# A change to a kernel

A Trainium2 kernel in Tile for eight cores. Each change is traced through the code before it is run; then its result is given, and at the end why.

## The inputs

From the reference program:

~~~python
D_MODEL = 1024
BATCH = 1
SEQ = 256
DEPTH = 1
ATT_HEADS = 8
ATT_HEAD_DIM = 64
ATT_WIDTH = ATT_HEADS * ATT_HEAD_DIM
MOBA_BLOCK = 256
MOBA_TOPK = 3
MOBA_QCHUNK = 32
HGRN_HEADS = 4
HGRN_EXPAND = 128
HGRN_VDIM = 128
HGRN_KEY_WIDTH = HGRN_HEADS * HGRN_EXPAND
HGRN_WIDTH = HGRN_HEADS * HGRN_VDIM
HGRN_CHUNK = 64
CONV_CH = 512
CONV_WIDTH = 31
N_BRANCH = 3
IN_COLS = 3 * ATT_WIDTH + 2 * HGRN_KEY_WIDTH + 2 * HGRN_WIDTH + 2 * CONV_CH + N_BRANCH * D_MODEL
N_GROUPS = 4
EXPERTS_PER_GROUP = 8
N_EXPERTS = N_GROUPS * EXPERTS_PER_GROUP
EXPERT_TOPK = 2
EXPERT_FF = 512
RMS_EPS = 1e-6
LN_EPS = 1e-5
NEG_INF = -1e30
kernel_name = 'hybrid_moba_hgrn2_conformer_hmoe'
_drawn_inputs = setup_float32
def setup_float32(seed: int = 0) -> dict:
    key = jax.random.key(0)
    ks = jax.random.split(key, 23)
    L, D = DEPTH, D_MODEL
    def nrm(k, shape, scale):
        return jax.random.normal(k, shape, jnp.float32) * scale
    return {
        'x': nrm(ks[0], (BATCH, SEQ, D), 1.0),
        'mix_norm_g': 1.0 + nrm(ks[1], (L, D), 0.02),
        'w_in': nrm(ks[2], (L, D, IN_COLS), D ** -0.5),
        'b_gate': nrm(ks[3], (L, N_BRANCH * D), 0.02),
        'q_norm_g': 1.0 + nrm(ks[4], (L, ATT_HEAD_DIM), 0.02),
        'k_norm_g': 1.0 + nrm(ks[5], (L, ATT_HEAD_DIM), 0.02),
        'lb_logits': nrm(ks[6], (L, HGRN_KEY_WIDTH), 0.1),
        'hgrn_norm_g': 1.0 + nrm(ks[7], (L, HGRN_VDIM), 0.02),
        'conv_w': nrm(ks[8], (L, CONV_WIDTH, CONV_CH), CONV_WIDTH ** -0.5),
        'conv_b': nrm(ks[9], (L, CONV_CH), 0.02),
        'conv_ln_g': 1.0 + nrm(ks[10], (L, CONV_CH), 0.02),
        'conv_ln_b': nrm(ks[11], (L, CONV_CH), 0.02),
        'w_att_o': nrm(ks[12], (L, ATT_WIDTH, D), ATT_WIDTH ** -0.5),
        'w_hgrn_o': nrm(ks[13], (L, HGRN_WIDTH, D), HGRN_WIDTH ** -0.5),
        'w_conv_o': nrm(ks[14], (L, CONV_CH, D), CONV_CH ** -0.5),
        'w_out': nrm(ks[15], (L, D, D), D ** -0.5),
        'ffn_norm_g': 1.0 + nrm(ks[16], (L, D), 0.02),
        'w_coarse': nrm(ks[17], (L, D, N_GROUPS), D ** -0.5),
        'b_coarse': nrm(ks[18], (L, N_GROUPS), 0.01),
        'w_fine': nrm(ks[19], (L, D, N_EXPERTS), D ** -0.5),
        'b_fine': nrm(ks[20], (L, N_EXPERTS), 0.01),
        'w_exp_in': nrm(ks[21], (L, N_EXPERTS, D, 2 * EXPERT_FF), D ** -0.5),
        'w_exp_out': nrm(ks[22], (L, N_EXPERTS, EXPERT_FF, D), EXPERT_FF ** -0.5),
    }
def setup_float32(seed=0):
    import zlib
    import numpy as np
    out = dict(_drawn_inputs(seed))
    spreads = {}
    factors = {'b_gate': 4.704,
     'q_norm_g': 11.907,
     'k_norm_g': 4.374,
     'hgrn_norm_g': 13.369,
     'conv_ln_b': 8.854,
     'b_coarse': 20.581,
     'b_fine': 10.177,
     'conv_b': 3.777,
     'conv_ln_g': 13.346,
     'ffn_norm_g': 4.197}
    for name, (base, spread) in spreads.items():
        noise = np.random.default_rng([zlib.crc32(name.encode()), seed]).standard_normal(out[name].shape)
        drawn = base * np.exp(spread * noise) if base else spread * noise
        out[name] = jnp.asarray(drawn.astype(out[name].dtype))
    for name, factor in factors.items():
        out[name] = (out[name] * factor).astype(out[name].dtype)
    return out
def setup_inputs():
    return {k: jnp.asarray(v).astype(jnp.bfloat16) for k, v in setup_float32(0).items()}
~~~

## The kernel

This version passes the check below.

~~~python
import contextlib
import numpy as np
import ml_dtypes
from concourse import mybir
import concourse.bass as bass
X8 = ("core_a", "core_b", "hbm")
BF = mybir.dt.bfloat16
F16 = mybir.dt.float16
F32 = mybir.dt.float32
I32 = mybir.dt.int32
AF = mybir.ActivationFunctionType
OP = mybir.AluOpType
AX = mybir.AxisListType
G8 = [list(range(8))]
NQ = 4
QI = 128 // NQ
LEV = (64, 32, 16, 8, 4, 2, 1, 128)
def input_shard_spec():
    return {
        "w_exp_in": (None, X8, None, None),
        "w_exp_out": (None, X8, None, None),
        "w_att_o": (None, None, X8),
        "w_hgrn_o": (None, None, X8),
        "w_conv_o": (None, None, X8),
        "conv_w": (None, None, X8),
        "conv_b": (None, X8),
        "conv_ln_g": (None, X8),
        "conv_ln_b": (None, X8),
    }
def _tables():
    t = np.arange(128)
    cols = []
    small = []
    for m in LEV[:7]:
        a = np.zeros((128, 128))
        for tt in range(128):
            b = tt // (2 * m)
            ref = b * 2 * m + m - 1
            if tt % (2 * m) >= m:
                a[ref + 1:tt + 1, tt] = 1
            else:
                a[tt + 1:ref + 1, tt] = 1
        if m >= 32:
            cols.append(a)
        else:
            small.append(sum(a[:, 32 * j:32 * j + 32] for j in range(4)))
    cols.append((t[:, None] > t[None, :]) * 1.0)
    cols.append((t[:, None] <= t[None, :]) * 1.0)
    cols += small
    masks = np.zeros((128, 6, 32))
    s = t % 32
    tt = np.arange(32)
    for i, m in enumerate((16, 8, 4, 2, 1)):
        masks[:, i] = ((s[:, None] // (2 * m) == tt[None] // (2 * m)) & (s[:, None] % (2 * m) < m) & (tt[None] % (2 * m) >= m))
    masks[:, 5] = s[:, None] == tt[None]
    cols.append(masks.reshape(128, 192))
    f16 = np.concatenate(cols, 1).astype(np.float16)
    eye = np.concatenate([np.eye(128), (t[:, None] % 64 == np.arange(64)[None]) * 1.0, np.tile(np.arange(1, 65), (128, 1))], 1).astype(np.float16)
    neg = np.where(t[None, :] > t[:, None], -1e30, 0.0).astype(ml_dtypes.bfloat16)
    return eye, f16, neg
class Ordered:
    def __init__(self, tc, eng):
        self.tc, self.eng, self.on = tc, eng, False
    def __getattr__(self, name):
        f = getattr(self.eng, name)
        def call(*a, **k):
            r = f(*a, **k)
            if self.on:
                self.tc.keep_in_program_order(r)
            return r
        return call
def kernel(tc, ins, outs):
    nc = tc.nc
    out = outs[0]
    V, S, T, P = (Ordered(tc, e) for e in (nc.vector, nc.scalar, nc.tensor, nc.gpsimd))
    def strict(on):
        V.on = S.on = T.on = P.on = on
    teye, tf16, tneg = _tables()
    ceye = nc.inline_tensor(teye, name="ceye")
    c16 = nc.inline_tensor(tf16, name="c16")
    cneg = nc.inline_tensor(tneg, name="cneg")
    sb_cm = tc.sbuf_pool(name="sb", bufs=1)
    ps_cm = tc.psum_pool(name="ps", bufs=7)
    pe_cm = tc.psum_pool(name="pe", bufs=1)
    with sb_cm as sb, ps_cm as ps, pe_cm as pe, contextlib.ExitStack() as stack:
        def bank(dt=F32, n=512, name="bank"):
            return ps.tile([128, n], dt, tag="bank", name=name)
        shared = dict(hq_z="jk0", sqk="jk1", rqk="h0", m0="jk1", m1="cb_z", m2="hg_z", hs="h0", aT="w_B",
                      SBm="cdiag", x2T="gh", x2q="ro", x2t="og", sg="w_ca", fin="w_C", part="xs", yx="E")
        def sbt(shape, dt, name):
            return sb.tile(shape, dt, tag=shared.get(name, name), name=name)
        S.preload_act_table_set("natural_log_exp_and_others")
        eyet = sbt([128, 256], F16, "eyet")
        nc.scalar.dma_start(out=eyet[:], in_=ceye[:, :])
        xs = sbt([128, 2, 1024], BF, "xs")
        for t in range(2):
            nc.sync.dma_start(out=xs[:, t], in_=ins["x"][0, 128 * t:128 * t + 128, :])
        k16 = sbt([128, tf16.shape[1]], F16, "k16")
        nc.sync.dma_start(out=k16[:], in_=c16[:, :])
        wh = sbt([128, 4, 128], BF, "wh")
        nc.sync.dma_start(out=wh[:], in_=ins["w_hgrn_o"][0].rearrange("(r p) n -> p r n", p=128))
        pall = nc.partition_id()
        pid = pv = ppid = pall
        ident = eyet[:, 0:128]
        eye64 = eyet[:, 128:192]
        w = ins["w_in"][0].rearrange("(k p) n -> p k n", p=128)
        wt = {}
        fifo = []
        def ld(out_, in_, depth=3.3):
            shp = list(out_.shape)
            run = shp[-1] * 2
            nb = int(np.prod(shp)) * 2
            us = nb / 330e3 * max(1.0, min(512.0 / run, 2.0))
            d = nc.sync.dma_start(out=out_, in_=in_)
            if us > 0.3:
                tot = us
                for dd, u in reversed(fifo):
                    tot += u
                    if tot > depth:
                        tc.add_manual_dep(d.ins, dd.ins.name, mybir.DependencyInfo(mybir.DependencyClass.Sync, mybir.DependencyReason.DATA), reason="queue depth")
                        break
                fifo.append((d, us))
            return d
        def wload(name, off, width):
            t_ = sbt([128, 8, width], BF, "w_" + name)
            ld(t_[:], w[:, :, bass.ds(off, width)], 5.0)
            wt[name] = t_
        arm = pid // 4
        rot = (pid + 4) % 8
        rowg = sbt([8, 128], BF, "rowg")
        rowc = sbt([16, 128], BF, "rowc")
        rows = sbt([5, 128], BF, "rows")
        rowq = sbt([2, 128], BF, "rowq")
        V.memset(rowc[:], 0.0)
        nc.scalar.dma_start(out=rowg[:], in_=ins["mix_norm_g"][0].rearrange("(k p) -> k p", p=128))
        wcab = sbt([128, 8, 128], BF, "w_ca")
        ld(wcab[:, :, 0:64], w[:, :, bass.ds(pid * 64 + 3584, 64)], 5.0)
        ld(wcab[:, :, 64:128], w[:, :, bass.ds(pid * 64 + 4096, 64)], 5.0)
        wload("A", rot * 128 + 1536 - arm * 1536, 128)
        wload("B", rot * 128 + 1024 - arm * 512, 128)
        wt["D"] = sbt([128, 8, 128], BF, "w_D")
        with tc.If(pid < 4):
            nc.sync.dma_start(out=wt["D"][:], in_=w[:, :, bass.ds(pid * 128 + 3072, 128)])
        wload("C", rot * 128 + 2048 - arm * 1024, 128)
        cpar = sbt([128, 3, 64], BF, "cpar")
        wgt = sbt([128, 8, 3, 128], BF, "w_g")
        wat = sbt([128, 4, 128], BF, "wat")
        wcv = sbt([64, 8, 128], BF, "wcv")
        wout = sbt([128, 8, NQ, QI], BF, "wout")
        wr = sbt([128, 36], BF, "wr")
        brt = sbt([128, 36], BF, "brt")
        for g in range(3):
            ld(wgt[:, :, g, :], w[:, :, bass.ds(pid * 128 + 4608 + 1024 * g, 128)], 5.0)
        for src, dst, n, p in (("w_att_o", wat[:], 4, 128), ("w_conv_o", wcv[:], 8, 64)):
            ld(dst, ins[src][0].rearrange("(r p) n -> p r n", p=p))
        for q in range(NQ):
            ld(wout[:, :, q, :], ins["w_out"][0].rearrange("(k p) n -> p k n", p=128)[:, :, bass.ds(pid * QI + q * 8 * QI, QI)])
        we = sbt([128, 4, 8, 1024], BF, "we")
        wo = sbt([128, 4, 4, 1024], BF, "wo")
        for e in range(4):
            for q in range(NQ):
                for rr in range(2):
                    ld(we[QI * q:QI * q + QI, e, 4 * rr:4 * rr + 4], ins["w_exp_in"][0, e, q * 8 * QI:(q + 1) * 8 * QI, :].rearrange("(r i) n -> i r n", r=8)[:, 4 * rr:4 * rr + 4, :])
        QW = 8 * QI
        for q in range(NQ):
            for hlf in range(2):
                for e in (2 * hlf, 2 * hlf + 1):
                    ld(wo[:, e, :, QW * q:QW * q + QW], ins["w_exp_out"][0, e].rearrange("(f p) n -> p f n", p=128)[:, :, QW * q:QW * q + QW])
        levc = k16[:, 512:672].rearrange("p (l t) -> p l t", l=5)
        masks = k16[:, 672:864].rearrange("p (l t) -> p l t", l=6)
        upto = k16[:, 384:512]
        iota1 = eyet[:, 192:256]
        levf = sbt([128, 5, 128], F16, "levf")
        V.memset(levf[:], 0.0)
        ones16 = sbt([128, 128], F16, "ones16")
        V.memset(ones16[:], 1.0)
        wz = sbt([128, 512], BF, "wz")
        V.memset(wz[:], 0.0)
        wb = bank(name="wb")
        for i in range(8):
            T.matmul(wb[:], lhsT=wz[:, 0:128], rhs=wz[:], start=True, stop=True)
        eps6 = sbt([128, 1], F32, "eps6")
        V.memset(eps6[:], 1e-6)
        eps5 = sbt([128, 1], F32, "eps5")
        V.memset(eps5[:], 1e-5)
        blk = sbt([128, 128], F16, "blk")
        V.memset(blk[:], 0.0)
        V.memset(blk[0:64, 0:64], 1.0)
        V.memset(blk[64:128, 64:128], 1.0)
        ones32 = sbt([128, 1], F32, "ones32")
        V.memset(ones32[:], 1.0)
        P.on = True
        P.dma_start(out=rowc[:, 0:64], in_=ins["conv_w"][0, 0:31:2, :])
        P.dma_start(out=rowc[0:15, 64:128], in_=ins["conv_w"][0, 1:31:2, :])
        for g in range(3):
            n = ("conv_b", "conv_ln_g", "conv_ln_b")[g]
            P.dma_start(out=cpar[:, g, :], in_=ins[n][0:1, :].to_broadcast([128, 64]))
        imk = sbt([128, 8, 128], F16, "imk")
        V.memset(imk[:], 0.0)
        for li, m in enumerate(LEV[:7]):
            P.tensor_copy(imk[:, li].rearrange("p (n two m) -> p n two m", two=2, m=m)[:, :, 0, :], ident.rearrange("p (n two m) -> p n two m", two=2, m=m)[:, :, 0, :])
        P.tensor_copy(imk[:, 7], ident)
        P.dma_start(out=rowq[0:1, :].rearrange("o (a d) -> o a d", a=2), in_=ins["q_norm_g"][0:1, :].unsqueeze(1).to_broadcast([1, 2, 64]))
        P.dma_start(out=rowq[1:2, :].rearrange("o (a d) -> o a d", a=2), in_=ins["k_norm_g"][0:1, :].unsqueeze(1).to_broadcast([1, 2, 64]))
        ub = sbt([128, 288], F16, "ub")
        V.memset(ub[:], 0.0)
        def nosync(a, b):
            tc.add_manual_dep(a.ins, b.ins.name, mybir.DependencyInfo(mybir.DependencyClass.NoSync, mybir.DependencyReason.DATA), reason="order")
        cstg = sbt([128, 2, 8, 6], F32, "cstg")
        aga = sbt([128, 8, 256], F16, "aga")
        agc = sbt([64, 8, 256], F16, "agc")
        mT = sbt([128, 8, 256], F16, "mT")
        lga = sbt([128, 8, 74], F32, "lga")
        Hl = sbt([128, 8, 2, 128], F16, "Hl")
        rsb = sbt([128, NQ, 8, 2 * QI], BF, "rsb")
        fing = sbt([128, NQ, 2, 8, QI], BF, "fing")
        cc = stack.enter_context(tc.collective(replica_groups=G8, shared_outs=[cstg[:], aga[:], agc[:], mT[:], lga[:], Hl[:], rsb[:], fing[:]], sems=6 + 2 * NQ))
        free_sems = list(cc.sems)
        def bcast(out_, in_, **kw):
            recv = free_sems.pop(0)
            inc = cc.remote_dma_broadcast_einops(out_, in_, remote_sem=recv, **kw)
            cc.wait_inc(recv, inc, acquire=[out_])
        def warm(n):
            b = bank(name="wb")
            for i in range(n):
                T.matmul(b[:], lhsT=wz[:, 0:128], rhs=wz[:], start=True, stop=True)
        def rsqrt(dst, src, scale, eps, tmp=None):
            S.activation(tmp, src, AF.Ln, bias=eps[0:tmp.shape[0], :], scale=scale)
            S.activation(dst, tmp, AF.Exp, scale=-0.5)
        pay = sbt([128, 256], F16, "pay")
        payc = sbt([64, 256], F16, "payc")
        yc = sbt([128, 2, 64], F32, "yc")
        cst = sbt([128, 2, 6], F32, "cst")
        ss = sbt([128, 2, 2], F32, "ss")
        jk0 = sbt([128, 1024], BF, "jk0")
        jk1 = sbt([128, 1024], BF, "jk1")
        rs = sbt([128, 2], F32, "rs")
        rst = sbt([128, 2], F32, "rst")
        h0 = sbt([128, 2, 1024], F16, "h0")
        gc = sbt([128, 8], F32, "gc")
        hT = sbt([128, 8, 256], F16, "hT")
        strict(True)
        gcol = bank(name="gcol")
        T.matmul(gcol[:, 0:8], lhsT=rowg[:], rhs=ident[0:8, 0:8], start=True, stop=True)
        for i in range(5):
            T.matmul(wb[:], lhsT=wz[:, 0:128], rhs=wz[:], start=True, stop=True)
        for t in range(2):
            S.activation(jk0[:, t * 512:t * 512 + 512], xs[:, t, 0:512], AF.Square, accum_out=ss[:, t, 0:1])
            V.scalar_tensor_tensor(jk1[:, t * 512:t * 512 + 512], xs[:, t, 512:1024], 1.0, xs[:, t, 512:1024], OP.mult, OP.mult, accum_out=ss[:, t, 1:2])
            V.tensor_tensor(ss[:, t, 0:1], ss[:, t, 0:1], ss[:, t, 1:2], OP.add)
        for t in range(2):
            rsqrt(rs[:, t:t + 1], ss[:, t, 0:1], 1.0 / 1024, eps6, tmp=rst[:, t:t + 1])
        for j in range(4):
            sl = slice(32 * j, 32 * j + 32)
            S.copy(levf[sl, :, sl], levc[sl])
        for t in range(2):
            V.tensor_scalar(h0[:, t], xs[:, t], rs[:, t:t + 1], None, OP.mult)
        V.tensor_copy(gc[:], gcol[:, 0:8])
        for k in range(8):
            b = bank(F16, 1024, "hTp")[:, 0:256]
            for t in range(2):
                T.transpose(b[:, t * 128:t * 128 + 128], h0[:, t, k * 128:k * 128 + 128], ident)
            if k in (0, 2, 3, 5, 6):
                V.tensor_scalar(hT[:, k, :], b, gc[:, k:k + 1], None, OP.mult)
            else:
                S.activation(hT[:, k, :], b, AF.Copy, scale=gc[:, k:k + 1])
        ccol = bank(name="ccol")
        T.matmul(ccol[:, 0:16], lhsT=rowc[:], rhs=ident[0:16, 0:16], start=True, stop=True)
        cw = sbt([128, 16], F32, "cw")
        V.tensor_copy(cw[:], ccol[:, 0:16])
        cdiag = sbt([128, 16, 64], F16, "cdiag")
        P.tensor_tensor(cdiag[:], eye64.unsqueeze(1).to_broadcast([128, 16, 64]), cw[:].unsqueeze(2).to_broadcast([128, 16, 64]), OP.mult)
        kneg = sbt([128, 128], BF, "kneg")
        P.dma_start(out=kneg[:], in_=cneg[:, :])
        P.dma_start(out=rows[4:5, :], in_=ins["hgrn_norm_g"][0:1, :])
        P.dma_start(out=rows[0:3, :], in_=ins["b_gate"][0].rearrange("(g n) -> g n", g=3)[:, bass.ds(ppid * 128, 128)])
        P.dma_start(out=rows[3:4, :].rearrange("o (q i) -> o q i", q=NQ), in_=ins["ffn_norm_g"][0:1].rearrange("o (q s i) -> o q s i", q=NQ, s=8)[:, :, bass.ds(ppid, 1), :].rearrange("o q s i -> o q (s i)"))
        Sm = sbt([128, 384], F16, "Sm")
        P.memset(Sm[:], 0.0)
        cols = sbt([128, 32], F32, "cols")
        qkg = sbt([128, 2], F32, "qkg")
        qg8 = sbt([128, 1], F32, "qg8")
        def params():
            pcol = bank(name="pcol")
            T.matmul(pcol[:, 0:5], lhsT=rows[:], rhs=ident[0:5, 0:5], start=True, stop=True)
            V.tensor_copy(cols[:, 0:5], pcol[:, 0:5])
        def params_qk():
            pcol = bank(name="pcol")
            T.matmul(pcol[:, 0:2], lhsT=rowq[:], rhs=ident[0:2, 0:2], start=True, stop=True)
            V.tensor_copy(qkg[:], pcol[:, 0:2])
            V.tensor_scalar(qg8[:], qkg[:, 0:1], 0.125, None, OP.mult)
        def projT(dst, wtile):
            for k in range(8):
                T.matmul(dst, lhsT=wtile(k), rhs=hT[:, k, :], start=(k == 0), stop=(k == 7), skip_group_check=True)
        def projN(dst3, wtile):
            for t in range(2):
                for k in range(8):
                    T.matmul(dst3[:, t, :], lhsT=hT[:, k, t * 128:t * 128 + 128], rhs=wtile(k), start=(k == 0), stop=(k == 7), skip_group_check=True)
        def softneg(z, name, shape):
            zc = sbt(shape, F32, name + "_z")
            V.tensor_scalar(zc[:], z, -44.0, None, OP.max)
            S.activation(zc[:], zc[:], AF.Exp, scale=-1.0)
            S.activation(zc[:], zc[:], AF.Ln, bias=1.0)
            return zc
        def sigm(z, name, shape):
            L = softneg(z, name, shape)
            S.activation(L[:], L[:], AF.Exp, scale=-1.0)
            return L
        def conv_mm():
            cab = bank(name="cab")[:, 0:256]
            projT(cab, lambda k: wcab[:, k, :])
            zb = sbt([128, 256], F32, "cb_z")
            V.tensor_scalar(zb[64:128, :], cab[64:128, :], -44.0, None, OP.max)
            S.activation(zb[64:128, :], zb[64:128, :], AF.Exp, scale=-1.0)
            S.activation(zb[64:128, :], zb[64:128, :], AF.Ln, bias=1.0)
            S.activation(zb[0:64, :], zb[64:128, :], AF.Exp, scale=-1.0)
            return cab, zb
        def conv_mul(cab, zb):
            V.tensor_tensor(ub[0:64, 30:286], cab[0:64, :], zb[0:64, :], OP.mult)
            V.tensor_copy(ub[64:128, 29:285], ub[0:64, 30:286])
        def conv_taps():
            cv = bank(name="cvb")[:, 0:128].rearrange("p (a c) -> p a c", a=2)
            for t in range(2):
                for i in range(16):
                    T.matmul(cv[:, t, :], lhsT=ub[:, t * 128 + 2 * i:t * 128 + 2 * i + 128], rhs=cdiag[:, i, :], start=(i == 0), stop=(i == 15), skip_group_check=True)
            V.tensor_tensor(yc[:], cv, cpar[:, 0:1, :].to_broadcast([128, 2, 64]), OP.add)
            for t in range(2):
                V.bn_stats(cst[:, t, :], yc[:, t, :])
        mv = sbt([128, 2, 2], F32, "mv")
        rc = sbt([128, 2], F32, "rc")
        rct = sbt([128, 2], F32, "rct")
        yn = sbt([128, 2, 64], F32, "yn")
        yo = sbt([128, 2, 64], F16, "yo")
        def ln_a():
            for t in range(2):
                V.bn_aggr(mv[:, t, :], cstg[:, t].rearrange("p r s -> p (r s)"))
            rsqrt(rc[:], mv[:, :, 1], 1.0, eps5, tmp=rct[:])
        def ln_b():
            for t in range(2):
                V.tensor_scalar(yc[:, t, :], yc[:, t, :], mv[:, t, 0:1], rc[:, t:t + 1], OP.subtract, OP.mult)
            V.tensor_tensor(yn[:], yc[:], cpar[:, 1:2, :].to_broadcast([128, 2, 64]), OP.mult)
            V.tensor_tensor(yn[:], yn[:], cpar[:, 2:3, :].to_broadcast([128, 2, 64]), OP.add)
            yl = sbt([128, 2, 64], F32, "yn_z")
            V.tensor_scalar(yl[:], yn[:], -44.0, None, OP.max)
            return yl
        def ln_c(syn):
            V.tensor_tensor(yo[:], yn[:], syn[:], OP.mult)
            ycp = bank(F16, 1024, "ycp")
            for t in range(2):
                T.transpose(ycp[0:64, t * 128:t * 128 + 128], yo[:, t, :], ident)
            V.tensor_copy(payc[:], ycp[0:64, 0:256])
        ge = sbt([128, 3, 256], F32, "ge")
        def gate_mm(g):
            gb = bank(name="gb")[:, 0:256]
            projT(gb, lambda k: wgt[:, k, g, :])
            return gb
        def gate_mm2(g):
            gb = ebt[:, 256 * g:256 * g + 256]
            projT(gb, lambda k: wgt[:, k, g, :])
            return gb
        def gate_cl(g, gb):
            V.tensor_scalar(ge[:, g, :], gb, cols[:, g:g + 1], -44.0, OP.add, OP.max)
        def gate_act(g):
            S.activation(ge[:, g, :], ge[:, g, :], AF.Exp, scale=-1.0)
            S.activation(ge[:, g, :], ge[:, g, :], AF.Ln, bias=1.0)
            S.activation(ge[:, g, :], ge[:, g, :], AF.Exp, scale=-1.0)
        iv = sbt([128, 2, 128], F16, "iv")
        qa = sbt([128, 2, 128], F16, "qa")
        gh = sbt([128, 256], F32, "gh")
        pr = sbt([128, 2, 384], F16, "pr")
        sm = sbt([128, 4], F32, "sm")
        E = sbt([128, 2, 9, 128], F16, "E")
        qk = sbt([128, 2, 256], F16, "qk")
        L2 = sbt([128, 2, 128], F16, "L2")
        SP = sbt([128, 2, 128], F16, "SP")
        hqz = sbt([128, 256], F32, "hq_z")
        rqk = sbt([128, 512], F32, "rqk")
        ebt = pe.tile([128, 512], F32, name="ebt")
        strict(True)
        with tc.If(pall < 4) as cmp1:
            sc = conv_mm()
            ftok = bank(name="ftok")[:, 0:256].rearrange("p (t n) -> p t n", t=2)
            projN(ftok, lambda k: wt["A"][:, k, :])
            zc = sbt([128, 2, 128], F32, "zc")
            ze = sbt([128, 2, 128], F32, "ze")
            V.tensor_scalar(zc[:], ftok, -44.0, None, OP.max)
            S.activation(ze[:], zc[:], AF.Exp, scale=-1.0)
            conv_mul(*sc)
            S.activation(L2[:], ze[:], AF.Ln, bias=1.0)
            S.activation(ze[:], ze[:], AF.Ln, bias=1.0)
            projT(ebt[:, 0:256], lambda k: wt["B"][:, k, :])
            V.tensor_scalar(hqz[:], ebt[:, 0:256], -44.0, None, OP.max)
            V.tensor_tensor(SP[:], zc[:], ze[:], OP.add)
            S.activation(hqz[:], hqz[:], AF.Exp, scale=-1.0)
            S.activation(hqz[:], hqz[:], AF.Ln, bias=1.0)
            S.activation(hqz[:], hqz[:], AF.Exp, scale=-1.0)
            conv_taps()
        with cmp1.Else():
            sc = conv_mm()
            projT(ebt[:, 0:256], lambda k: wt["A"][:, k, :])
            projT(ebt[:, 256:512], lambda k: wt["B"][:, k, :])
            conv_mul(*sc)
            sqk = sbt([128, 512], BF, "sqk")
            S.activation(sqk[:], ebt[:], AF.Square)
            sqb = bank(name="sqb")
            T.matmul(sqb[:], lhsT=blk[:], rhs=sqk[:], start=True, stop=True)
            conv_taps()
            rsqrt(rqk[:], sqb[:], 1.0 / 64, eps6, tmp=rqk[:])
        bcast(cstg[:], cst[:], repeat="R p h s -> S p h R s")
        P.dma_start(out=brt[:, 0:4], in_=ins["b_coarse"][0:1, :].to_broadcast([128, 4]))
        P.dma_start(out=brt[:, 4:36], in_=ins["b_fine"][0:1, :].to_broadcast([128, 32]))
        for q in range(NQ):
            P.dma_start(out=wr[QI * q:QI * q + QI, 0:4], in_=ins["w_coarse"][0, bass.ds(ppid * QI + q * 8 * QI, QI), :])
            P.dma_start(out=wr[QI * q:QI * q + QI, 4:36], in_=ins["w_fine"][0, bass.ds(ppid * QI + q * 8 * QI, QI), :])
        with tc.If(pall < 4) as cmp2:
            def half(ap, m):
                return ap.rearrange("p h (n two m) -> p h n two m", two=2, m=m)[:, :, :, 1, :]
            def emul(li):
                if li == 7:
                    V.tensor_tensor(E[:, 1, 7, :], qa[:, 1, :], E[:, 1, 7, :], OP.mult)
                else:
                    V.tensor_tensor(half(E[:, :, li, :], LEV[li]), half(qa[:], LEV[li]), half(E[:, :, li, :], LEV[li]), OP.mult)
            V.tensor_tensor(qa[:].rearrange("p a b -> p (a b)"), ebt[:, 0:256], hqz[:], OP.mult)
            for gq in range(2):
                for hf in range(2):
                    b = bank(name="dlt")
                    cl, ll, dl = (slice(0, 2), slice(256, 512), slice(0, 256)) if gq == 0 else (slice(2, 5), slice(0, 384), slice(384, 512))
                    big = k16[:, 0:256] if gq == 0 else k16[:, 256 + 128 * hf:384 + 128 * hf]
                    T.matmul(b[:, dl], lhsT=L2[:, hf, :], rhs=big, start=True, stop=False, skip_group_check=True)
                    T.matmul(b[:, ll], lhsT=L2[:, hf, :], rhs=levf[:, cl, :].rearrange("p a b -> p (a b)"), start=False, stop=False, skip_group_check=True)
                    n = 384 if gq and hf else 512
                    T.matmul(b[:, 0:n], lhsT=SP[:, hf, :], rhs=imk[:, 4 * gq:4 * gq + 4, :].rearrange("p a b -> p (a b)")[:, 0:n], start=False, stop=True, skip_group_check=True)
                    S.activation(E[:, hf, 4 * gq:4 * gq + 4, :].rearrange("p a b -> p (a b)"), b[:], AF.Exp, scale=-1.0)
                for li in range(4 * gq, 4 * gq + 4):
                    emul(li)
            b = bank(name="dlt")
            for hf in range(2):
                T.matmul(b[:, hf * 128:hf * 128 + 128], lhsT=SP[:, hf, :], rhs=ident, start=True, stop=True, skip_group_check=True)
            S.activation(E[:, :, 8, :], b[:, 0:256].rearrange("p (h t) -> p h t", h=2), AF.Exp, scale=-1.0)
            hgp = bank(name="hgp")[:, 0:256]
            projT(hgp, lambda k: wt["D"][:, k, :])
            SA = bank(name="SA")
            for hf in range(2):
                T.matmul(SA[0:64, hf * 128 + 64:hf * 128 + 128], lhsT=E[:, hf, 0, 0:64], rhs=E[:, hf, 0, 64:128], start=True, stop=True, skip_group_check=True)
                for b in range(2):
                    T.matmul(SA[64 * b:64 * b + 32, hf * 128 + 64 * b + 32:hf * 128 + 64 * b + 64],
                             lhsT=E[:, hf, 1, 64 * b:64 * b + 32], rhs=E[:, hf, 1, 64 * b + 32:64 * b + 64], start=True, stop=True, skip_group_check=True)
            SB = bank(name="SBk")[:, 0:384].rearrange("p (l h t) -> p l h t", l=6, h=2)
            for li in range(6):
                for hf in range(2):
                    for j in range(4):
                        sl = slice(32 * j, 32 * j + 32)
                        kk_ = E[:, hf, 2 + li, sl] if li < 5 else E[:, hf, 8, sl]
                        qq_ = E[:, hf, 2 + li, sl] if li < 5 else qa[:, hf, sl]
                        T.matmul(SB[sl, li, hf, :], lhsT=kk_, rhs=qq_, start=True, stop=True, skip_group_check=True)
            T.matmul(SA[:, 256:384], lhsT=E[:, 0, 7, :], rhs=E[:, 1, 7, :], start=True, stop=True, skip_group_check=True)
            Sm3 = Sm[:, 0:256].rearrange("p (h t) -> p h t", h=2)
            SA3 = SA[:, 0:256].rearrange("p (h t) -> p h t", h=2)
            S.copy(Sm3[0:64, :, 64:128], SA3[0:64, :, 64:128])
            for b in range(2):
                S.copy(Sm3[64 * b:64 * b + 32, :, 64 * b + 32:64 * b + 64], SA3[64 * b:64 * b + 32, :, 64 * b + 32:64 * b + 64])
            S.copy(Sm[:, 256:384], SA[:, 256:384])
            ln_a()
            sgh = sigm(hgp, "hg", [128, 256])
            SBm = sbt([128, 6, 2, 32], F32, "SBm")
            V.tensor_tensor(SBm[:], SB, masks.unsqueeze(2).to_broadcast([128, 6, 2, 32]), OP.mult)
            SBr = sbt([128, 2, 32], F32, "SBr")
            V.tensor_reduce(SBr[:], SBm[:].rearrange("p l h t -> p h t l"), AX.X, OP.add)
            ivp = bank(name="ivp")[:, 0:256].rearrange("p (t n) -> p t n", t=2)
            projN(ivp, lambda k: wt["C"][:, k, :])
            S.copy(iv[:], ivp)
            params()
            for j in range(4):
                sl = slice(32 * j, 32 * j + 32)
                V.tensor_copy(Sm3[sl, :, sl], SBr[sl, :, :])
            yl = ln_b()
            V.scalar_tensor_tensor(gh[:], hgp, cols[:, 4:5], sgh[:], OP.mult, OP.mult)
            g2b = gate_mm(2)
            oT = bank(name="oT")[:, 0:256]
            T.matmul(oT[:, 0:128], lhsT=iv[:, 0, :], rhs=Sm[:, 0:128], start=True, stop=True, skip_group_check=True)
            T.matmul(oT[:, 128:256], lhsT=iv[:, 0, :], rhs=Sm[:, 256:384], start=True, stop=False, skip_group_check=True)
            T.matmul(oT[:, 128:256], lhsT=iv[:, 1, :], rhs=Sm[:, 128:256], start=False, stop=True, skip_group_check=True)
            so = sbt([128, 256], BF, "so")
            S.activation(so[:], oT, AF.Square)
            og = sbt([128, 256], F32, "og")
            V.tensor_tensor(og[:], oT, gh[:], OP.mult)
            sob = bank(name="sob")
            T.matmul(sob[:, 0:256], lhsT=ones16[:], rhs=so[:], start=True, stop=True)
            ro = sbt([128, 256], F32, "ro")
            S.activation(yl[:], yl[:], AF.Exp, scale=-1.0)
            S.activation(ro[:], sob[:, 0:256], AF.Ln, bias=eps6[:], scale=1.0 / 128)
            S.activation(yl[:], yl[:], AF.Ln, bias=1.0)
            S.activation(ro[:], ro[:], AF.Exp, scale=-0.5)
            S.activation(yl[:], yl[:], AF.Exp, scale=-1.0)
            gate_cl(2, g2b)
            gate_mm2(0)
            V.tensor_tensor(pay[:], og[:], ro[:], OP.mult)
            ln_c(yl)
            gate_mm2(1)
            gate_act(2)
        with cmp2.Else():
            params_qk()
            V.scalar_tensor_tensor(qk[:, 0, :], ebt[:, 0:256], qg8[:], rqk[:, 0:256], OP.mult, OP.mult)
            V.scalar_tensor_tensor(qk[:, 1, :], ebt[:, 256:512], qkg[:, 1:2], rqk[:, 256:512], OP.mult, OP.mult)
            ivp = bank(name="ivp")[:, 0:256].rearrange("p (t n) -> p t n", t=2)
            projN(ivp, lambda k: wt["C"][:, k, :])
            S.copy(iv[:], ivp)
            nm = sbt([128, 4], F32, "nm")
            scrs = []
            for hh in range(2):
                hs_ = slice(64 * hh, 64 * hh + 64)
                s0 = bank(name="scr")[:, 0:128]
                T.matmul(s0, lhsT=qk[hs_, 0, 0:128], rhs=qk[hs_, 1, 0:128], start=True, stop=False, skip_group_check=True)
                T.matmul(s0, lhsT=ident, rhs=kneg[:], start=False, stop=True, skip_group_check=True)
                s1 = bank(name="scr")[:, 0:256]
                T.matmul(s1, lhsT=qk[hs_, 0, 128:256], rhs=qk[hs_, 1, :], start=True, stop=False, skip_group_check=True)
                T.matmul(s1[:, 128:256], lhsT=ident, rhs=kneg[:], start=False, stop=True, skip_group_check=True)
                scrs += [s0, s1]
            for c_ in range(4):
                V.tensor_reduce(nm[:, c_:c_ + 1], scrs[c_], AX.X, OP.max, negate=True)
                sl = slice(128, 384) if c_ % 2 else slice(0, 128)
                S.activation(pr[:, c_ // 2, sl], scrs[c_], AF.Exp, bias=nm[:, c_:c_ + 1], accum_out=sm[:, c_:c_ + 1])
                if c_ == 1:
                    ln_a()
            g2b = gate_mm(2)
            gate_mm2(0)
            params()
            yl = ln_b()
            rsm = sbt([128, 4], F32, "rsm")
            V.reciprocal(rsm[:], sm[:])
            oa = bank(name="oab")[:, 0:256]
            ptps = []
            for hh in range(2):
                for t, sl in enumerate((slice(0, 128), slice(128, 384))):
                    c_ = 2 * hh + t
                    V.tensor_scalar(pr[:, hh, sl], pr[:, hh, sl], rsm[:, c_:c_ + 1], None, OP.mult)
                ptp = bank(F16, 1024, "ptp")
                for i in range(3):
                    T.transpose(ptp[:, i * 128:i * 128 + 128], pr[:, hh, i * 128:i * 128 + 128], ident)
                ptps.append(ptp)
            S.activation(yl[:], yl[:], AF.Exp, scale=-1.0)
            S.activation(yl[:], yl[:], AF.Ln, bias=1.0)
            S.activation(yl[:], yl[:], AF.Exp, scale=-1.0)
            gate_cl(2, g2b)
            gate_act(2)
            pts = []
            for hh in range(2):
                pt = sbt([128, 3, 128], F16, "pt%d" % hh)
                V.tensor_copy(pt[:].rearrange("p a b -> p (a b)"), ptps[hh][:, 0:384])
                pts.append(pt)
            for hh in range(2):
                pt = pts[hh]
                hs_ = slice(64 * hh, 64 * hh + 64)
                T.matmul(oa[hs_, 0:128], lhsT=iv[:, 0, hs_], rhs=pt[:, 0, :], start=True, stop=True, skip_group_check=True)
                T.matmul(oa[hs_, 128:256], lhsT=iv[:, 0, hs_], rhs=pt[:, 1, :], start=True, stop=False, skip_group_check=True)
                T.matmul(oa[hs_, 128:256], lhsT=iv[:, 1, hs_], rhs=pt[:, 2, :], start=False, stop=True, skip_group_check=True)
            S.copy(pay[:], oa)
            ln_c(yl)
            gate_mm2(1)
        strict(False)
        T.on = True
        bcast(agc[:], payc[:], repeat="R p f -> S p R f")
        bcast(aga[:], pay[:], repeat="R p f -> S p R f")
        for g in range(2):
            gate_cl(g, ebt[:, 256 * g:256 * g + 256])
            gate_act(g)
        warm(5)
        xsl = sbt([128, 2, NQ, QI], BF, "xsl")
        for t in range(2):
            V.tensor_copy(xsl[:, t], xs[:, t].rearrange("p (q s i) -> p q s i", q=NQ, s=8)[:, :, bass.ds(pv, 1), :].rearrange("p q s i -> p q (s i)"))
        xrp = bank(name="xrp")
        for t in range(2):
            T.matmul(xrp[:, t * 128:t * 128 + 128], lhsT=xsl[:, t].rearrange("p q i -> p (q i)"), rhs=ident, start=True, stop=True, skip_group_check=True)
        xrT = sbt([128, 256], F32, "xrT")
        S.copy(xrT[:], xrp[:, 0:256])
        ya, yv, yr = bank(name="ya"), bank(name="yv"), bank(name="yr")
        for r in range(8):
            T.matmul(yv[:, 0:256], lhsT=wcv[:, r, :], rhs=agc[:, r, :], start=(r == 0), stop=(r == 7))
        for r in range(4):
            T.matmul(ya[:, 0:256], lhsT=wat[:, r, :], rhs=aga[:, 4 + r, :], start=(r == 0), stop=(r == 3))
        for r in range(4):
            T.matmul(yr[:, 0:256], lhsT=wh[:, r, :], rhs=aga[:, r, :], start=(r == 0), stop=(r == 3))
        m0 = sbt([128, 256], F32, "m0")
        m1 = sbt([128, 256], F32, "m1")
        m2 = sbt([128, 256], F32, "m2")
        mg = sbt([128, 256], F16, "mg")
        V.tensor_tensor(m2[:], yv[:, 0:256], ge[:, 2, :], OP.mult)
        V.tensor_tensor(m0[:], ya[:, 0:256], ge[:, 0, :], OP.mult)
        V.tensor_tensor(m0[:], m0[:], m2[:], OP.add)
        V.tensor_tensor(m1[:], yr[:, 0:256], ge[:, 1, :], OP.mult)
        V.tensor_tensor(mg[:], m0[:], m1[:], OP.add)
        warm(10)
        bcast(mT[:], mg[:], repeat="R p f -> S p R f")
        wo_ = wout[:].rearrange("p k q i -> p k (q i)")
        x2b = bank(name="x2b")
        for k in range(8):
            T.matmul(x2b[:, 0:256], lhsT=wo_[:, k, :], rhs=mT[:, k, :], start=(k == 0), stop=(k == 7))
        x2T = sbt([128, 256], F32, "x2T")
        V.tensor_tensor(x2T[:], x2b[:, 0:256], xrT[:], OP.add)
        x2g = sbt([128, 256], F16, "x2g")
        V.tensor_scalar(x2g[:], x2T[:], cols[:, 3:4], None, OP.mult)
        x2q = sbt([128, 256], F32, "x2q")
        S.activation(x2q[:], x2T[:], AF.Square)
        lgb = bank(name="lgb")
        for t in range(2):
            T.matmul(lgb[:, t * 37:t * 37 + 36], lhsT=x2g[:, t * 128:t * 128 + 128], rhs=wr[:], start=True, stop=True, skip_group_check=True)
            T.matmul(lgb[:, t * 37 + 36:t * 37 + 37], lhsT=x2q[:, t * 128:t * 128 + 128], rhs=ones32[:], start=True, stop=True, skip_group_check=True)
        lgx = sbt([128, 74], F32, "lgx")
        V.tensor_copy(lgx[:], lgb[:, 0:74])
        htp = bank(F16, 1024, "htp")
        for t in range(2):
            T.transpose(htp[:, t * 128:t * 128 + 128], x2g[:, t * 128:t * 128 + 128], ident)
        hx = sbt([128, 256], F16, "hx")
        S.copy(hx[:], htp[:, 0:256])
        bcast(lga[:], lgx[:], repeat="R p f -> S p R f")
        bcast(Hl[:].rearrange("p r a f -> p r (a f)"), hx[:], repeat="R p f -> S p R f")
        x2n = bank(name="x2n")
        for t in range(2):
            for k in range(8):
                T.matmul(x2n[:, t * 128:t * 128 + 128], lhsT=mT[:, k, t * 128:t * 128 + 128], rhs=wo_[:, k, :], start=(k == 0), stop=(k == 7), skip_group_check=True)
        x2t = sbt([128, NQ, 2, QI], F32, "x2t")
        V.tensor_tensor(x2t[:].rearrange("p q t i -> p t q i"), x2n[:, 0:256].rearrange("p (t q i) -> p t q i", t=2, q=NQ), xsl[:], OP.add)
        warm(14)
        ls = sbt([128, 2, 37], F32, "ls")
        lgv = lga[:].rearrange("p r (t c) -> p t c r", t=2)
        V.tensor_reduce(ls[:, :, 36:37], lgv[:, :, 36:37, :], AX.X, OP.add)
        r2 = sbt([128, 2], F32, "r2")
        r2t = sbt([128, 2], F32, "r2t")
        rsqrt(r2[:], ls[:, :, 36], 1.0 / 1024, eps6, tmp=r2t[:])
        V.tensor_reduce(ls[:, :, 0:36], lgv[:, :, 0:36, :], AX.X, OP.add)
        lg = sbt([128, 2, 36], F32, "lg")
        for t in range(2):
            V.scalar_tensor_tensor(lg[:, t, :], ls[:, t, 0:36], r2[:, t:t + 1], brt[:], OP.mult, OP.add)
        cmx = sbt([128, 2], F32, "cmx")
        V.tensor_reduce(cmx[:], lg[:, :, 0:4], AX.X, OP.max)
        ed = sbt([128, 2, 36], F32, "ed")
        V.tensor_tensor(ed[:, :, 0:4], lg[:, :, 0:4], cmx[:].unsqueeze(2).to_broadcast([128, 2, 4]), OP.subtract)
        gz = sbt([128, 2, 4], F32, "gz")
        V.tensor_scalar(gz[:], ed[:, :, 0:4], 0.0, -1e30, OP.is_lt, OP.mult)
        fm = sbt([128, 2, 4, 8], F32, "fm")
        V.tensor_tensor(fm[:], lg[:, :, 4:36].rearrange("p t (g e) -> p t g e", g=4), gz[:].unsqueeze(3).to_broadcast([128, 2, 4, 8]), OP.add)
        t8 = sbt([128, 2, 8], F32, "t8")
        for t in range(2):
            V.max(t8[:, t, :], fm[:, t].rearrange("p g e -> p (g e)"))
        se = sbt([128, 2, 32], F32, "se")
        V.tensor_tensor(se[:], fm[:].rearrange("p t g e -> p t (g e)"), t8[:, :, 1:2].to_broadcast([128, 2, 32]), OP.is_ge)
        mk = sbt([128, 2, 4], F16, "mk")
        V.tensor_copy(mk[:], se[:, :, bass.ds(pv * 4, 4)])
        V.tensor_tensor(ed[:, :, 4:36], fm[:].rearrange("p t g e -> p t (g e)"), t8[:, :, 0:1].to_broadcast([128, 2, 32]), OP.subtract)
        V.tensor_scalar(ed[:], ed[:], -80.0, None, OP.max)
        ex = sbt([128, 2, 36], F32, "ex")
        S.activation(ex[:], ed[:], AF.Exp)
        rkb = bank(name="rkb")
        rk = rkb[:, 0:8].rearrange("p (a e) -> p a e", a=2)
        T.matmul(rk[:, 0, :], lhsT=upto, rhs=mk[:, 0, :], start=True, stop=True, skip_group_check=True)
        T.matmul(rk[:, 1, :], lhsT=ones16[:], rhs=mk[:, 0, :], start=True, stop=False, skip_group_check=True)
        T.matmul(rk[:, 1, :], lhsT=upto, rhs=mk[:, 1, :], start=False, stop=True, skip_group_check=True)
        T.matmul(rkb[:, 8:12], lhsT=ones16[:], rhs=mk[:, 0, :], start=True, stop=False, skip_group_check=True)
        T.matmul(rkb[:, 8:12], lhsT=ones16[:], rhs=mk[:, 1, :], start=False, stop=True, skip_group_check=True)
        warm(6)
        slt = sbt([128, 2, 4], F32, "slt")
        V.tensor_tensor(slt[:], rk, mk[:], OP.mult)
        selr = sbt([128, 2, 4, 64], F16, "selr")
        selw = sbt([128, 2, 4, 64], F16, "selw")
        hs = sbt([128, 8, 256], F16, "hs")
        aT = sbt([128, 4, 4, 64], BF, "aT")
        sg = sbt([128, 4, 64], F32, "sg")
        sT = sbt([128, 2, 2, 128], F16, "sT")
        yx = sbt([128, 2, 1024], BF, "yx")
        part = sbt([128, NQ, 8, 2, QI], BF, "part")
        fin = sbt([128, NQ, 2 * QI], BF, "fin")
        sel = sbt([128, 2, 4, 64], F16, "sel")
        V.tensor_tensor(sel[:].rearrange("p a e s -> p (a e) s"),
                        slt[:].rearrange("p a e -> p (a e)").unsqueeze(2).to_broadcast([128, 8, 64]),
                        iota1.unsqueeze(1).to_broadcast([128, 8, 64]), OP.is_equal)
        for a in range(2):
            V.tensor_scalar(selr[:, a].rearrange("p e s -> p (e s)"), sel[:, a].rearrange("p e s -> p (e s)"), r2[:, a:a + 1], None, OP.mult)
        V.tensor_tensor(ex[:, :, 4:36], ex[:, :, 4:36], se[:], OP.mult)
        sc = sbt([128, 2, 2], F32, "sc")
        V.tensor_reduce(sc[:, :, 0:1], ex[:, :, 0:4], AX.X, OP.add)
        V.tensor_reduce(sc[:, :, 1:2], ex[:, :, 4:36], AX.X, OP.add)
        sf = sbt([128, 2], F32, "sf")
        V.tensor_tensor(sf[:], sc[:, :, 0], sc[:, :, 1], OP.mult)
        V.reciprocal(sf[:], sf[:])
        cm = sbt([128, 2, 4], F32, "cm")
        V.tensor_tensor(cm[:], ex[:, :, bass.ds(pv * 4 + 4, 4)], sf[:].unsqueeze(2).to_broadcast([128, 2, 4]), OP.mult)
        P.tensor_tensor(selw[:].rearrange("p a e s -> p (a e) s"), sel[:].rearrange("p a e s -> p (a e) s"),
                        cm[:].rearrange("p a e -> p (a e)").unsqueeze(2).to_broadcast([128, 8, 64]), OP.mult)
        last = None
        for k2 in (1, 3, 0, 2):
            b = bank(name="hsp")
            for kk in range(2):
                k = 2 * k2 + kk
                for a in range(2):
                    T.matmul(b[:, kk * 256:kk * 256 + 256], lhsT=Hl[:, k, a, :],
                             rhs=selr[:, a].rearrange("p e s -> p (e s)"), start=(a == 0), stop=(a == 1), skip_group_check=True)
            last = (V.tensor_copy if k2 % 2 else S.copy)(hs[:, 2 * k2:2 * k2 + 2, :].rearrange("p a b -> p (a b)"), b[:])
        nosync(S.preload_act_table_set("silu_and_others"), last)
        for e in range(4):
            b = bank(name="g1").rearrange("p (f s) -> p f s", f=8)
            for f in range(8):
                for k in range(8):
                    T.matmul(b[:, f, :], lhsT=we[:, e, k, f * 128:f * 128 + 128], rhs=hs[:, k, e * 64:e * 64 + 64], start=(k == 0), stop=(k == 7), skip_group_check=True)
            S.activation(sg[:], b[:, 0:4, :], AF.Silu)
            V.tensor_tensor(aT[:, e], b[:, 4:8, :], sg[:], OP.mult)
        stp = bank(F16, 1024, "stp")
        for p_ in range(2):
            for a in range(2):
                T.transpose(stp[:, (p_ * 2 + a) * 128:(p_ * 2 + a + 1) * 128], selw[:, a, 2 * p_:2 * p_ + 2, :].rearrange("p e s -> p (e s)"), ident)
        V.tensor_copy(sT[:].rearrange("p a b c -> p (a b c)"), stp[:, 0:512])
        def finish_q(q):
            fb = bank(name="fb")
            for r in range(8):
                T.matmul(fb[:, 0:2 * QI], lhsT=ident, rhs=rsb[:, q, r, :], start=(r == 0), stop=(r == 7))
            V.tensor_tensor(fin[:, q], fb[:, 0:2 * QI], x2t[:, q].rearrange("p a i -> p (a i)"), OP.add)
            bcast(fing[:, q], fin[:, q].rearrange("p (a i) -> p a i", a=2), repeat="R p a i -> S p a R i")
            nc.sync.dma_start(out=out[0, :, q * QW:(q + 1) * QW].rearrange("(a t) d -> t a d", a=2), in_=fing[:, q].rearrange("p a r i -> p a (r i)"))
        def g2(q, p_):
            b = bank(name="g2")
            for f in range(4):
                for ee in range(2):
                    T.matmul(b[64 * ee:64 * ee + 64, 0:QW], lhsT=aT[:, 2 * p_ + ee, f, :], rhs=wo[:, 2 * p_ + ee, f, q * QW:(q + 1) * QW], start=(f == 0), stop=(f == 3), skip_group_check=True)
            (V.tensor_copy if p_ else S.copy)(yx[:, p_, q * QW:(q + 1) * QW], b[:, 0:QW])
        def g2_last(q):
            h = QW // 2
            for c in range(2):
                b = bank(name="g2")
                for f in range(4):
                    for ee in range(2):
                        T.matmul(b[64 * ee:64 * ee + 64, 0:h], lhsT=aT[:, 2 + ee, f, :], rhs=wo[:, 2 + ee, f, q * QW + h * c:q * QW + h * c + h], start=(f == 0), stop=(f == 3), skip_group_check=True)
                (V.tensor_copy if c else S.copy)(yx[:, 1, q * QW + h * c:q * QW + h * c + h], b[:, 0:h])
        def comb(q):
            for a in range(2):
                b = bank(name="cb")
                for p_ in range(2):
                    T.matmul(b[:, 0:QW], lhsT=sT[:, p_, a, :], rhs=yx[:, p_, q * QW:(q + 1) * QW], start=(p_ == 0), stop=(p_ == 1), skip_group_check=True)
                (V.tensor_copy if a else S.copy)(part[:, q, :, a, :], b[:, 0:QW].rearrange("p (s i) -> p s i", s=8))
            bcast(rsb[:, q], part[:, q].rearrange("p s a i -> p s (a i)"), rearrange="R p S f -> S p R f")
        for q in range(NQ - 1):
            g2(q, 0)
            g2(q, 1)
            if q:
                comb(q - 1)
        q = NQ - 1
        g2(q, 0)
        comb(q - 1)
        g2_last(q)
        finish_q(0)
        comb(q)
        for q in range(1, NQ):
            finish_q(q)
~~~

## The check

Each version is built for the chip and then run in the instruction-level simulator with its race detector on. The run must end, and the outputs must be finite and agree with the reference within bounds. A version can fail by a data race, a semaphore race, a deadlock, NaN or inf, wrong values, a read of memory that it has not written, or a refusal by the build. The simulator fills memory that was never written with NaN and refuses most reads of bytes that still belong to an earlier tile. Tile gives a tile its slot at its first write; tiles of one tag take their slots in the order in which the code first writes them, while other ready work may be reordered; a deadlock over slots is found when the kernel is built.

## Change 1, to the kernel above

~~~diff
--- before.py
+++ after.py
@@ -21,6 +21,7 @@
         "w_exp_out": (None, X8, None, None),
         "w_att_o": (None, None, X8),
         "w_hgrn_o": (None, None, X8),
+        "w_out": (None, X8, None),
         "w_conv_o": (None, None, X8),
         "conv_w": (None, None, X8),
         "conv_b": (None, X8),
@@ -146,15 +147,14 @@
         wgt = sbt([128, 8, 3, 128], BF, "w_g")
         wat = sbt([128, 4, 128], BF, "wat")
         wcv = sbt([64, 8, 128], BF, "wcv")
-        wout = sbt([128, 8, NQ, QI], BF, "wout")
+        wrow = sbt([128, 1024], BF, "wrow")
         wr = sbt([128, 36], BF, "wr")
         brt = sbt([128, 36], BF, "brt")
         for g in range(3):
             ld(wgt[:, :, g, :], w[:, :, bass.ds(pid * 128 + 4608 + 1024 * g, 128)], 5.0)
         for src, dst, n, p in (("w_att_o", wat[:], 4, 128), ("w_conv_o", wcv[:], 8, 64)):
             ld(dst, ins[src][0].rearrange("(r p) n -> p r n", p=p))
-        for q in range(NQ):
-            ld(wout[:, :, q, :], ins["w_out"][0].rearrange("(k p) n -> p k n", p=128)[:, :, bass.ds(pid * QI + q * 8 * QI, QI)])
+        ld(wrow[:], ins["w_out"][0])
         we = sbt([128, 4, 8, 1024], BF, "we")
         wo = sbt([128, 4, 4, 1024], BF, "wo")
         for e in range(4):
@@ -164,6 +164,11 @@
         QW = 8 * QI
         for q in range(NQ):
             for hlf in range(2):
+                if q == NQ - 1 and hlf:
+                    for fh in range(2):
+                        for e in (2, 3):
+                            ld(wo[:, e, 2 * fh:2 * fh + 2, QW * q:QW * q + QW], ins["w_exp_out"][0, e].rearrange("(f p) n -> p f n", p=128)[:, 2 * fh:2 * fh + 2, QW * q:QW * q + QW])
+                    break
                 for e in (2 * hlf, 2 * hlf + 1):
                     ld(wo[:, e, :, QW * q:QW * q + QW], ins["w_exp_out"][0, e].rearrange("(f p) n -> p f n", p=128)[:, :, QW * q:QW * q + QW])
         levc = k16[:, 512:672].rearrange("p (l t) -> p l t", l=5)
@@ -561,6 +566,8 @@
         T.on = True
         bcast(agc[:], payc[:], repeat="R p f -> S p R f")
         bcast(aga[:], pay[:], repeat="R p f -> S p R f")
+        wrp = sbt([128, 8, NQ, QI], BF, "wrp")
+        P.tensor_copy(wrp[:], wrow[:].rearrange("p (q s i) -> p s q i", q=NQ, s=8))
         for g in range(2):
             gate_cl(g, ebt[:, 256 * g:256 * g + 256])
             gate_act(g)
@@ -589,12 +596,17 @@
         V.tensor_tensor(m0[:], m0[:], m2[:], OP.add)
         V.tensor_tensor(m1[:], yr[:, 0:256], ge[:, 1, :], OP.mult)
         V.tensor_tensor(mg[:], m0[:], m1[:], OP.add)
+        pb = sbt([128, 8, 256], F16, "pb")
+        for g in range(4):
+            b = bank(name="pbb")
+            for h in range(2):
+                T.matmul(b[:, h * 256:h * 256 + 256], lhsT=wrp[:, 2 * g + h].rearrange("p q i -> p (q i)"), rhs=mg[:], start=True, stop=True, skip_group_check=True)
+            (V.tensor_copy if g % 2 else S.copy)(pb[:, 2 * g:2 * g + 2, :].rearrange("p a b -> p (a b)"), b[:])
         warm(10)
-        bcast(mT[:], mg[:], repeat="R p f -> S p R f")
-        wo_ = wout[:].rearrange("p k q i -> p k (q i)")
+        bcast(mT[:], pb[:], rearrange="R p S f -> S p R f")
         x2b = bank(name="x2b")
         for k in range(8):
-            T.matmul(x2b[:, 0:256], lhsT=wo_[:, k, :], rhs=mT[:, k, :], start=(k == 0), stop=(k == 7))
+            T.matmul(x2b[:, 0:256], lhsT=ident, rhs=mT[:, k, :], start=(k == 0), stop=(k == 7))
         x2T = sbt([128, 256], F32, "x2T")
         V.tensor_tensor(x2T[:], x2b[:, 0:256], xrT[:], OP.add)
         x2g = sbt([128, 256], F16, "x2g")
@@ -617,7 +629,7 @@
         x2n = bank(name="x2n")
         for t in range(2):
             for k in range(8):
-                T.matmul(x2n[:, t * 128:t * 128 + 128], lhsT=mT[:, k, t * 128:t * 128 + 128], rhs=wo_[:, k, :], start=(k == 0), stop=(k == 7), skip_group_check=True)
+                T.matmul(x2n[:, t * 128:t * 128 + 128], lhsT=mT[:, k, t * 128:t * 128 + 128], rhs=ident, start=(k == 0), stop=(k == 7), skip_group_check=True)
         x2t = sbt([128, NQ, 2, QI], F32, "x2t")
         V.tensor_tensor(x2t[:].rearrange("p q t i -> p t q i"), x2n[:, 0:256].rearrange("p (t q i) -> p t q i", t=2, q=NQ), xsl[:], OP.add)
         warm(14)
@@ -723,12 +735,13 @@
             (V.tensor_copy if p_ else S.copy)(yx[:, p_, q * QW:(q + 1) * QW], b[:, 0:QW])
         def g2_last(q):
             h = QW // 2
+            bs = [bank(name="g2") for _ in range(2)]
+            for f in range(4):
+                for ee in range(2):
+                    for c in range(2):
+                        T.matmul(bs[c][64 * ee:64 * ee + 64, 0:h], lhsT=aT[:, 2 + ee, f, :], rhs=wo[:, 2 + ee, f, q * QW + h * c:q * QW + h * c + h], start=(f == 0), stop=(f == 3), skip_group_check=True)
             for c in range(2):
-                b = bank(name="g2")
-                for f in range(4):
-                    for ee in range(2):
-                        T.matmul(b[64 * ee:64 * ee + 64, 0:h], lhsT=aT[:, 2 + ee, f, :], rhs=wo[:, 2 + ee, f, q * QW + h * c:q * QW + h * c + h], start=(f == 0), stop=(f == 3), skip_group_check=True)
-                (V.tensor_copy if c else S.copy)(yx[:, 1, q * QW + h * c:q * QW + h * c + h], b[:, 0:h])
+                (V.tensor_copy if c else S.copy)(yx[:, 1, q * QW + h * c:q * QW + h * c + h], bs[c][:, 0:h])
         def comb(q):
             for a in range(2):
                 b = bank(name="cb")
~~~

### Trace

1. The hunks in order.
 - Input spec: `w_out` gains `(None, X8, None)`, so `ins["w_out"][0]` becomes [128, 1024].
 - `wout` [128, 8, 4, 32] is replaced by `wrow` [128, 1024], filled by one `ld`.
 - The last `wo` loads (q = 3, hlf = 1) are split by `fh`.
 - `wrp` [128, 8, 4, 32] is new, a GpSimd `tensor_copy` of `wrow`.
 - `pb` [128, 8, 256] F16 is new, with four "bank" tiles named `pbb`. The `mT` broadcast switches from `repeat` to `rearrange`.
 - `x2b` and `x2n` use `ident` in place of `wo_`.
 - `g2_last` interleaves two banks.

2. Does the row shard match `mg`? Gate columns start at `pid * 128 + 4608 + 1024 * g`, and the output-projection weights are column shards of 128. So `mg` on core r holds merged features 128r to 128r+127. Row shard r of `w_out` holds exactly those contraction rows. The partial product over K = 128 is well formed.

3. `wrp` index. `"p (q s i) -> p s q i"` with q=4, s=8, i=32 gives wrp[s,q,i] = wrow[256q+32s+i]. First s=0,q=0: column 0. Middle s=3,q=2: 608. Last s=7,q=3,i=31: 1023. The removed code took `pid * QI + q * 8 * QI`, the same columns for s = pid. Both operands of the copy are in SBUF, which GpSimd can reach. `wrow` is written by its `ld` before this read, and Tile derives that wait. This closes.

4. `pb` banks. For g=0, h=0 writes columns 0:256 and h=1 writes 256:512 of one 2 KiB bank, each with `start=True`. The second start clears written-bits in the bank but not data, as the Trainium skill's PSUM page states, and h=0 was already complete in one matmul. g=3 covers s=6 and 7. The evacuations fill pb[:, 0:2] through pb[:, 6:8], so all 8 slices are written. `mg` needs `ya`, `yv` and `yr` to be read already, so their slots can be released; four `pbb` tiles fit among seven without a cycle.

5. Exchange. `bcast(mT[:], pb[:], rearrange="R p S f -> S p R f")` has the form used in `comb`: source [128, 8, f], destination [128, 8, f]. Core S receives slice S from each R. The semaphore pops are `cstg`, `agc`, `aga`, `mT`, `lga`, `Hl`, then 4 `rsb` and 4 `fing`: 14 = 6 + 2*4. The count is unchanged.

6. Sums. `x2b` = sum over k of ident.T @ mT[:, k, :], that is [(q i), tokens], the layout that `xrT` has. `x2n` for t uses lhsT mT[:, k, t-slice] and rhs `ident`, giving [tokens, (q i)], the layout `x2t` reads. Accumulation is in fp32; the partials are rounded once to F16, small beside the existing F16 roundings. No value fault follows.

7. `wo` loads. For q=3, hlf=1 the pairs (fh, e) = (0,2), (0,3), (1,2), (1,3) cover f 0:2 and 2:4 of both experts, columns 768:1024. `break` leaves only the `hlf` loop, on its last trip. Nothing stays unwritten.

8. `g2_last`. For c=0 and c=1 the tiles are distinct banks. Within each, ee=0 uses partitions 0–63 and ee=1 uses 64–127, so different quadrants, and f runs 0 to 3 with start only at f=0. Interleaving c cannot clear the other bank's bits. Two live slots out of seven close the deadlock question.

9. Space. The removed `wout` had 8\*4\*32\*2 = 2048 B per partition. New are `wrow` 2048, `wrp` 2048 and `pb` 8\*256\*2 = 4096. The net is +6144 B. None of the three names is in `shared`, so each takes its own tag. The pool has one slot per tag, sized to the largest sharer, rounded to 32 B. Does the total fit? In bytes:
 - `eyet` 512, `xs`/`part` 4096, `k16` 1728, `wh` 1024, four row tiles 1024: 8384.
 - `w_ca`, `w_A`, `w_B`, `w_C`, `w_D` 10240; `cpar` 384; `w_g` 6144; `wat` 1024; `wcv` 2048; `wrow` 2048; `wr`, `brt` 192: 22080, running 30464.
 - `we` 65536, `wo` 32768: running 128768.
 - `levf` 1280, `ones16` 256, `wz` 1024, eps tiles 64, `blk` 256, `ones32` 32, `imk` 2048, `ub` 576: running 134304.
 - `cstg` 384, `aga`, `agc`, `mT` 12288, `lga` 2368, `Hl`, `rsb`, `fing` 12288: running 161632.
 - `pay`, `payc`, `yc` 1536, `cst`, `ss` 96, `jk0`, `jk1` 4096, `rs`, `rst` 64, `h0` 4096, `gc` 32, `hT` 4096: running 175648.
 - `cw` 64, `cdiag` 2048, `kneg` 256, `Sm` 768, `cols`, `qkg`, `qg8` 192, `cb_z` 1024, `mv`, `rc`, `rct` 96, `yn`, `yo`, `yn_z` 1280, `ge` 3072: running 184448.
 - `iv`, `qa` 1024, `gh` 1024, `pr` 1536, `sm` 32, `E` 4608, `qk` 1024, `L2`, `SP` 1024, `zc`, `ze` 2048, `hg_z` 1024, `SBr` 256, `so`, `og`, `ro` 2560, `nm`, `rsm` 64, `pt0`, `pt1` 1536: running 202208.
 - `xsl` 512, `xrT` 1024, `mg` 512, `wrp` 2048, `pb` 4096, `x2g` 512, `lgx` 320, `hx` 512, `ls` 320, `r2`, `r2t` 64: running 212128.
 - `lg`, `ed`, `ex` 864, `fm`, `se` 512, `t8` 64, `cmx`, `gz`, `mk`, `slt` 128: running 213696. `sel`, `selr`, `selw`, `sT` 4096 and `sc`, `sf`, `cm` 96: total 217888.

10. The limit. The Trainium skill's SBUF page gives 224 KiB active less 16 KiB of descriptor scratch, about 208 KiB = 212992 B. The total exceeds it by 4896 B. Before the change it was 217888 − 6144 = 211744 B, 1248 B under. That agrees with the passing version fitting, and any growth above 1248 B overflows. Even `pb` alone, at 4096 B against the freed 2048 B, would not fit.

11. Could lifetimes save it? `h0`, `hT` and `w_A` are dead by the time `pb` is written, but in this kernel slots are shared only through equal tags, and `sbt` maps `pb`, `wrp` and `wrow` to themselves. The pool stays open to the end. The only escape is a usable size above 208 KiB, which the printed lines do not show.

12. Weighing. The projection rewrite, the exchange, the split loads and the interleaved banks all close. The one fault is space: the SBUF pool needs 217888 B per partition against 212992 B, met while building and on every schedule. The forecast is a refusal by the build for lack of SBUF.

Verdict before the run: the build refuses it (chance of passing: 14 in 100).

### Result

The version was refused by the build.

~~~text
ValueError: Not enough space for pool "sb" with 212.78125 kb per partition, max_allocated=0 in MemoryType.SB. There was 207.8740234375 kb per partition left
Pool allocated at kernel.py:103
~~~

## Trying a fix

Steps 9 and 10 found this: pool "sb" needs 212.78125 kb, the 217888 B counted. The message leaves 207.8740234375 kb, 212863 B, so 5025 B must go. Tagging `pb` onto dead `hT` and `wrp` onto dead `w_A`, equal sizes, returns 6144 B.

~~~diff
--- before.py
+++ after.py
@@ -88,5 +88,6 @@
             return ps.tile([128, n], dt, tag="bank", name=name)
         shared = dict(hq_z="jk0", sqk="jk1", rqk="h0", m0="jk1", m1="cb_z", m2="hg_z", hs="h0", aT="w_B",
-                      SBm="cdiag", x2T="gh", x2q="ro", x2t="og", sg="w_ca", fin="w_C", part="xs", yx="E")
+                      SBm="cdiag", x2T="gh", x2q="ro", x2t="og", sg="w_ca", fin="w_C", part="xs", yx="E",
+                      pb="hT", wrp="w_A")
         def sbt(shape, dt, name):
             return sb.tile(shape, dt, tag=shared.get(name, name), name=name)
~~~

The total falls to 211744 B, 1119 B below the space left. `w_A` is last read in the first If and `hT` in the second, both traced before `wrp` and `pb`, so neither new wait closes a cycle. Neither tag has a later tile. The new risk is a second fault in the exchange or in `g2_last`, hidden by the refusal; the trace found none there. Chance of passing: 88 in 100.

The patched version passed the check.

The run confirms that two tags cure the space fault for the check; the patched version was not run on a chip. It passed as a whole, so no hunk is proven alone. What it gives up is some freedom of order: `wrp`, which needed only `wrow`, now also waits for the last read of `w_A` in the first If. The 2048 B slot of `imk`, last read in the second If, is another place for `wrp`.

## Why change 1 failed

The rule that decides the case is in the message, and slots are shared only by tag, from the code's `shared.get(name, name)` in a pool with `bufs=1`. Before the change the pool needed 211744 B and so had 1119 B to spare; that margin alone protected these lines. `wrow` is paid for by `wout`, so the growth is `wrp` and `pb`, 6144 B, which neither of them took from a dead tile.

On a chip. The build refuses this version, so no program exists and nothing reaches a chip.

The trace in hindsight. Steps 9 and 10 decided it, and the sum in step 9 holds to the byte. Step 10 is false in its margins, having taken the Trainium skill's approximate 208 KiB as exact. "exceeds it by 4896 B" is 5025 B; "1248 B under" is 1119 B, and "any growth above 1248 B overflows" holds but is not the bound, since overflow begins above 1119 B. Step 12 repeats the false limit in "against 212992 B", which is 129 B too high. The open doubt in step 11, "The only escape is a usable size above 208 KiB", is settled by the space the build reports. The steps on the exchange, the partial sums and the banks were not run on the failing version; the patched version, whose edit changes only tags, passed.

To carry over. When a change adds tiles to a nearly full pool, add up in bytes each tag's slot, sized to its largest tile and times `bufs`, and compare the sum with the space the build leaves the pool. New tiles with tags of their own are fine while the sum fits. Where it does not, a new tile can take the tag of a tile that is dead by its first write.
